# A change to a kernel

A Trainium2 kernel in Tile. Each change is traced through the code before it is run; then its result is given, and at the end why.

## The inputs

From the reference program:

~~~python
D_MODEL = 2048
BATCH = 1
SEQ = 256
DEPTH = 1
DEC_BATCH = 8
DEC_SEQ = 8
PAST_LEN = 2048
PAGE_SIZE = 128
MIX_WIDTH = D_MODEL
C_CONV = MIX_WIDTH // 2
CONV_WIDTH = 31
RWKV_HEAD_DIM = 64
RWKV_WIDTH = MIX_WIDTH - C_CONV
RWKV_HEADS = RWKV_WIDTH // RWKV_HEAD_DIM
DECAY_LORA = 96
A_LORA = 96
GATE_LORA = 256
N_RWKV_COLS = 3 * RWKV_WIDTH + DECAY_LORA + A_LORA + GATE_LORA
N_IN_COLS = 2 * C_CONV + N_RWKV_COLS
N_MEM = 256
XA_HEADS = 4
XA_HEAD_DIM = D_MODEL // XA_HEADS
D_FF = 11 * D_MODEL // 4
FFN_CONV_WIDTH = 3
RMS_EPS = 1e-6
LN_EPS = 1e-5
GN_EPS = 64e-5
kernel_name = 'hymba_conformer_rwkv7_convffn_xattn_step'
~~~

The reference program's inputs, by name, type and shape:

~~~text
x_prompt: float32 [1, 256, 2048]
x_sample: float32 [8, 8, 2048]
cache_mem_k: float32 [1, 8, 256, 4, 512]
cache_mem_v: float32 [1, 8, 256, 4, 512]
state_conv: float32 [1, 8, 30, 1024]
state_shift: float32 [1, 8, 3520]
state_wkv: float32 [1, 8, 16, 64, 64]
state_ffn: float32 [1, 8, 2, 11264]
mem_prompt: float32 [1, 256, 2048]
norm_mix_pre: float32 [1, 2048]
w_in: float32 [1, 2048, 5568]
conv_dw: float32 [1, 31, 1024]
conv_dw_b: float32 [1, 1024]
conv_ln_g: float32 [1, 1024]
conv_ln_b: float32 [1, 1024]
rwkv_mu: float32 [1, 3520]
w0: float32 [1, 1024]
w_lora: float32 [1, 96, 1024]
a0: float32 [1, 1024]
a_lora: float32 [1, 96, 1024]
g_lora: float32 [1, 256, 1024]
k_k: float32 [1, 1024]
k_a: float32 [1, 1024]
r_k: float32 [1, 1024]
ln_x_g: float32 [1, 1024]
ln_x_b: float32 [1, 1024]
w_out: float32 [1, 2048, 2048]
norm_mix_post: float32 [1, 2048]
norm_xa_pre: float32 [1, 2048]
norm_mem: float32 [1, 2048]
w_q: float32 [1, 2048, 2048]
w_k: float32 [1, 2048, 2048]
w_v: float32 [1, 2048, 2048]
w_o: float32 [1, 2048, 2048]
norm_xa_post: float32 [1, 2048]
norm_ffn_pre: float32 [1, 2048]
w_up: float32 [1, 2048, 11264]
ffn_dw: float32 [1, 3, 11264]
ffn_dw_b: float32 [1, 11264]
w_down: float32 [1, 5632, 2048]
norm_ffn_post: float32 [1, 2048]
~~~

## The kernel

This version passes the check below. Parts that the changes do not touch are left out, as marked.

~~~python
import math
from contextlib import ExitStack
import concourse.bass as bass
import concourse.tile as tile
from concourse import mybir
from concourse.masks import make_identity
from concourse._compat import with_exitstack
F32 = mybir.dt.float32
F16 = mybir.dt.float16
U8 = mybir.dt.uint8
AF = mybir.ActivationFunctionType
ALU = mybir.AluOpType
AX = mybir.AxisListType
PSUM = bass.MemoryType.PSUM
P = 128
NPR = 256
NB = 8
NT = 8
NS = NB * NT
T = NPR + NS
D = 2048
KD = D // P
# ... lines 23 to 25 left out
KF = FF // P
CW = 31
SX = 32.0
SW = 1024.0
INV = 1.0 / (SX * SW)
C1 = -0.5 * math.exp(-0.5)
RING = 1024
AHEAD = 1200
PRI = 3000
LAT = 1.2
CLAT = 20.0
# ... lines 37 to 53 stand in the diff
    id16 = cst.tile([P, P], F16, name="id16")
    V.tensor_copy(id16, ident)
    ones = cst.tile([P, P], F32, name="ones")
    V.memset(ones, 1.0)
    bones = cst.tile([P, P], F32, name="bones")
# ... lines 59 to 63 left out
    V.tensor_tensor(dsel, ident[:, 0:64], ident[:, 64:128], ALU.add)
# ... lines 65 to 68 left out
    LM = cst.tile([P, 7, 64], F16, name="LM")
    bmask = cst.tile([P, NB], F32, name="bmask")
    EM = cst.tile([P, 64], U8, name="EM")
    RM = cst.tile([P, 330], F16, name="RM")
# ... lines 73 to 76 left out
        G.affine_select(out=t, in_=t, compare_op=ALU.is_ge, fill=0.0, base=base, pattern=pattern, channel_multiplier=cm)
    vr = tc.alloc_tile_pool(name="vr", bufs=1)
    with tc.tile_pool(name="mk", bufs=1) as mk:
# ... lines 80 to 94 left out
        V.tensor_tensor(bmask, bm[:, 0], bm[:, 1], ALU.add)
# ... lines 96 to 107 left out
    vD_names = ["norm_mix_pre", "norm_mix_post", "norm_xa_pre", "norm_mem", "norm_xa_post", "norm_ffn_pre", "norm_ffn_post"]
    vR_names = ["conv_ln_g", "conv_ln_b", "conv_dw_b", "w0", "a0", "k_k", "k_a", "r_k", "ln_x_g", "ln_x_b"]
# ... lines 110 to 112 left out
    cdw = cst.tile([P, 8, CW], F32, name="cdw")
    stR = cst.tile([P, NB, 26], F32, name="stR")
    stL = cst.tile([96, NB, 2], F32, name="stL")
    def wpiece(src, k0, nk, segs):
        n = sum(c for _, c in segs) * nk
        with tc.high_priority(offset=AHEAD):
            raw = ring.tile([P, RING], F32, tag="raw", bufs=3, name="raw")
# ... lines 120 to 124 left out
            hi = ring.tile([P, RING], F16, tag="whi", bufs=3, name="whi")
# ... lines 126 to 129 left out
    def dense_steps(psum, src, KT, segs, mts, op, N, evac):
        tot = sum(c for _, c in segs)
        nk = RING // tot
        while KT % nk:
            nk -= 1
        accs = [psum.tile([P, 512], F32, tag="acc", name="acc", **({"bufs": 2} if psum is psA else {})) for _ in mts]
        for k0 in range(0, KT, nk):
            hi, lo = wpiece(src, k0, nk, segs)
            for mi, (sg, off, w) in enumerate(mts):
                base = sum(c for _, c in segs[:sg]) * nk
                for k in range(nk):
                    c = base + k * segs[sg][1] + off
                    kt = k0 + k
                    xh, xl = op(kt)
                    st = kt == 0
                    mm(accs[mi][:w, :N], hi[:, c:c + w], xh, st, False)
                    mm(accs[mi][:w, :N], hi[:, c:c + w], xl, False, False)
                    mm(accs[mi][:w, :N], lo[:, c:c + w], xh, False, kt == KT - 1)
                    yield
                if k0 + nk == KT:
                    r_ = evac(mi, accs[mi])
                    if r_ is not None:
                        yield from r_
    def dense(*a):
        for _ in dense_steps(*a):
            pass
    def opn(t):
        return lambda k: (t[:, k, 0, :], t[:, k, 1, :])
    def split(dh, dl, src, scale):
        A.activation(dh, src, AF.Copy, scale=scale)
        V.scalar_tensor_tensor(dl, src, scale, dh, ALU.mult, ALU.subtract)
    def norm_in(pool, psum, loads, gcol, op):
# ... lines 162 to 174 left out
        rs = pool.tile([P, 4], F32, tag="nrs", name="nrs")
# ... lines 176 to 192 left out
    opA = tc.alloc_tile_pool(name="opA", bufs=1, side="right")
    h1 = opA.tile([P, KD, 2, T], F16, tag="h", name="h1")
    rwmix = opA.tile([P, 8, 2, T], F16, name="rwmix")
    cvmix = opA.tile([P, 8, 2, T], F16, name="cvmix")
    cvs = opA.tile([P, 2, T], F32, name="cvs")
# ... lines 198 to 200 left out
            return psA.tile([P, 512], F32, tag="T", bufs=2, name=name)
        with tc.high_priority(offset=3 * AHEAD):
# ... lines 203 to 248 left out
    vD = {nm: vecD[:, 16 * n:16 * n + 16] for n, nm in enumerate(vD_names)}
    vR = {nm: vecR[:, 8 * n:8 * n + 8] for n, nm in enumerate(vR_names)}
# ... lines 251 to 257 left out
    ra = tc.alloc_tile_pool(name="ra", bufs=1, side="right", reuse_waits="tile")
    rb = tc.alloc_tile_pool(name="rb", bufs=2, side="right", reuse_waits="tile")
# ... lines 260 to 264 left out
    for t_ in ABs_ + AMs_ + AMss_ + BDs_:
# ... lines 266 to 269 left out
    def shift(acc, w, st, mu, shi, tag, pool=None):
# ... lines 271 to 298 left out
    def unit(nm, C):
        t_ = rb.tile([C, nm * C], F32, tag="GG" + ("p" if C == P else "s"), name="GG")
# ... lines 301 to 305 left out
        psT = psA.tile([P, 512], F32, tag="T", bufs=2, name="psT")
# ... lines 307 to 356 left out
    streams = []
    def spawn(g_):
        streams.append(Stream(g_))
        return streams[-1]
# ... lines 361 to 372 left out
    def drive(g_):
        for _ in g_:
            while step():
                pass
# ... lines 377 to 379 left out
    def until(cond):
        while not cond():
            idle()
    def join(*ss):
        while not all(s_.done for s_ in ss):
# ... lines 385 to 388 left out
    def sm(t_):
        return t_[:, 256:320].rearrange("p (b e) -> p b e", e=NT)
# ... lines 391 to 394 left out
    def prepare(i, r, k, v):
        c = slice(i, i + 1)
        lw = ra.tile([96, 2, P], F32, tag="lw", name="lw")
        with tc.high_priority(offset=AHEAD):
# ... lines 399 to 409 left out
        ps = etile("pss")
# ... lines 411 to 464 left out
        kt = rb.tile([P, T], F32, tag="kt", name="kt")
# ... lines 466 to 473 left out
        kh = ra.tile([P, 2, NS], F32, tag="kh", name="kh")
# ... lines 475 to 478 left out
        px = etile("px")
# ... lines 480 to 484 left out
        px = etile("px")
# ... lines 486 to 490 left out
        px = etile("px")
# ... lines 492 to 496 left out
    def pair(i, AR, bt, kt, bon, tvkb, ts_, pc):
# ... lines 498 to 549 left out
        _, (XR, SD) = yield from join(inv_, sst_)
# ... lines 551 to 609 left out
        def sample_part():
# ... lines 611 to 616 left out
            for q in range(2):
                G.tensor_tensor(kx[q], ts_[:, 1].unsqueeze(1).broadcast_to([P, 4, P]),
                                bmask[:, 4 * q:4 * q + 4].unsqueeze(2).broadcast_to([P, 4, P]), ALU.mult)
            yield from invert(AMS[:, 0], GGs, 2, 64, 3)
            yield from solve(64, 2, AMS[:, 1:4], GGs, ts_[0:64, 0], from_cache(0), from_cache(1))
            px = mtile("pSn")
            for q in range(2):
                for h in range(2):
                    hc = slice(64 * h, 64 * h + 64)
                    mm(px[hc, q * 256:(q + 1) * 256], ts_[:, 0, hc], kx[q][:, :, hc], True, True, True)
            for q in range(2):
                bq = slice(4 * q, 4 * q + 4)
                SN = ra.tile([P, 4, HD], F32, tag="SN", name="SN")
                V.tensor_tensor(SN, px[:, q * 256:(q + 1) * 256].rearrange("p (b j) -> p b j", j=HD), SD[:, bq], ALU.add)
                for h in range(2):
                    SP.dma_start(O[7][0][bq, 2 * i + h].rearrange("b i j -> i b j"), SN[64 * h:64 * h + 64])
        yield from join(spawn(prompt_part()), spawn(sample_part()))
        Y6 = Y.rearrange("p c (h f) -> p (c h) f", f=HD)
        st = rb.tile([P, 4, 6], F32, tag="st", name="st")
        V.tensor_reduce(st[:, 0, :], Y6, AX.X, ALU.add)
        V.tensor_scalar(st[:, 0, :], st[:, 0, :], 1.0 / HD, None, ALU.mult)
        V.tensor_tensor(Y6, Y6, st[:, 0, :].unsqueeze(2).broadcast_to([P, 6, HD]), ALU.subtract)
        y2 = ra.tile([P, 6, HD], F32, tag="y2", name="y2")
        A.activation(y2, Y6, AF.Square)
        V.tensor_reduce(st[:, 1, :], y2, AX.X, ALU.add)
        V.tensor_scalar(st[:, 2, :], st[:, 1, :], 1.0 / HD, 64e-5, ALU.mult, ALU.add)
        G.tensor_tensor(st[:, 3, :], st[:, 2, :], nhalf[:, 0:6], ALU.pow)
        V.tensor_tensor(Y6, Y6, st[:, 3, :].unsqueeze(2).broadcast_to([P, 6, HD]), ALU.mult)
        gw = ra.tile([P, 2, P], F32, tag="gw", name="gw")
        with tc.high_priority(offset=AHEAD):
            SP.dma_start(gw, I["g_lora"][0][:, i * P:(i + 1) * P].rearrange("(k p) c -> p k c", p=P))
# ... lines 648 to 653 left out
        px = mtile("pYt")
# ... lines 655 to 658 left out
        A.activation(yo, px[:, :T], AF.Identity, bias=vR["ln_x_b"][:, c], scale=vR["ln_x_g"][:, c])
        G.tensor_tensor(yo, yo, bon, ALU.add)
        G.tensor_tensor(yo, yo, g, ALU.mult)
        split(rwmix[:, i, 0, :], rwmix[:, i, 1, :], yo, SX)
    scf = I["state_conv"][0].rearrange("b j c -> (b j) c")
    pasts, tailed = [0], [0]
    def past(sc, GB):
        gs = GB[:, 286:590].rearrange("p (b e) -> p b e", e=38)
        yield 5.0
        px = mtile("pcs")
        for z in range(2):
            turn(px[:, z * 120:(z + 1) * 120], sc[:, z, :], ident[:120, :120])
        A.activation(gs[:, :, 0:30], px[:, 0:240].rearrange("p (b e) -> p b e", e=30), AF.Copy)
        pasts[0] += 1
    def tails(c, GB, gs):
        tl = ra.tile([P, NS], F32, tag="ctl", name="ctl")
        G.tensor_copy(tl.rearrange("p (b e) -> p b e", e=NT), gs[:, :, 30:38])
        yield CLAT
        px = mtile("pco")
        turn(px[0:30, 0:P], GB[:, 256:286], ident)
        turn(px[0:64, P:2 * P], tl, ident)
        co = ra.tile([64, 2, P], F32, tag="co", name="co")
        A.activation(co[0:30, 0, :], px[0:30, 0:P], AF.Copy)
        A.activation(co[:, 1, :], px[0:64, P:2 * P], AF.Copy)
        SP.dma_start(O[2][0, 0][:, c * P:(c + 1) * P], co[0:30, 0, :])
# ... lines 684 to 689 stand in the diff
            gate[mi] = acc
            if mi == 0:
                return
            th = ra.tile([P, T], F32, tag="cth", name="cth")
            A.activation(th, acc[:, :T], AF.Tanh, scale=0.5 * INV)
            ga = ra.tile([P, T], F32, tag="cga", name="cga")
            A.activation(ga, gate[0][:, :T], AF.Copy, scale=0.5 * INV)
            gs = GB[:, 286:590].rearrange("p (b e) -> p b e", e=38)
            until(lambda: pasts[0] > c)
# ... lines 699 to 713 stand in the diff
        for i in range(8):
            while (i // 2, i % 2) not in xs3 or i - hdone[0] > 2:
                yield 0.3
            x_ = xs3[i // 2, i % 2]
            got[i] = yield from prepare(i, x_["r"], x_["k"], x_["v"])
            edone[0] += 1
    def second_stage(par):
        for i in range(par, 8, 2):
            while i not in got:
                yield 0.3
            yield 1.0
            yield from pair(i, *got[i])
            hdone[0] += 1
    def columns(q):
        part = {0: {}, 1: {}}
        def ev(kind, t0):
            def f_(mi, acc):
                t_ = t0 + 2 * q + mi
                until(lambda: edone[0] >= 2 * q + mi - 1)
                part[mi][kind] = shift(acc, P, stR[:, :, t_], vRmu[:, t_:t_ + 1], t_, f"{kind}x")
                if len(part[mi]) == 3:
                    xs3[q, mi] = part[mi]
            return f_
        for kind, t0 in (("k", 8), ("r", 0), ("v", 16)):
# ... lines 738 to 744 stand in the diff
        with tc.high_priority(offset=AHEAD):
            SP.dma_start(sc, scf[:, c * P:(c + 1) * P].rearrange("(a r) c -> r a c", r=120))
        spawn(past(sc, GB))
        yield from dense_steps(psA, w_in, KD, [(c * P, P), (W + c * P, P)], [(0, 0, P), (1, 0, P)], opn(h1), T, conv_evac(c, GB))
    mst = cst.tile([P, 2, 8], F32, name="mst")
    def memo_steps():
        for j in range(2):
            for q in range(4):
                xm = ring.tile([P, RING], F32, tag="raw", bufs=3, name="xm")[:, 0:512]
                SP.dma_start(xm, I["mem_prompt"][0, j * P:(j + 1) * P, q * 512:(q + 1) * 512])
                jk = ring.tile([P, RING], F16, tag="whi", bufs=3, name="xj")[:, 0:512]
                A.activation(jk, xm, AF.Square, accum_out=mst[:, j, q:q + 1])
                px = psA.tile([P, 512], F32, tag="acc", bufs=2, name="pm")
                for z in range(4):
                    turn(px[:, z * P:(z + 1) * P], xm[:, z * P:(z + 1) * P], ident)
                clock[0] += 0.9
                yield
                for z in range(4):
                    f, cols = 4 * q + z, slice(j * P, (j + 1) * P)
# ... lines 764 to 766 left out
            V.tensor_reduce(mst[:, j, 4:5], mst[:, j, 0:4], AX.X, ALU.add)
            V.tensor_scalar(mst[:, j, 5:6], mst[:, j, 4:5], 1.0 / D, 1e-6, ALU.mult, ALU.add)
            G.tensor_tensor(mst[:, j, 6:7], mst[:, j, 5:6], nhalf[:, 0:1], ALU.pow)
            V.tensor_scalar(mst[:, j, 7:8], mst[:, j, 6:7], INV, None, ALU.mult)
    def mem_steps(src, dst):
        for n in range(4):
            accs = [psA.tile([P, 512], F32, tag="acc", name="acck", bufs=2) for _ in range(2)]
            for k0 in range(0, KD, 2):
                hi, lo = wpiece(src, k0, 2, [(n * 512, 512)])
                for j in range(2):
                    for k in range(2):
                        kt, c, cols = k0 + k, slice(k * 512, (k + 1) * 512), slice(j * P, (j + 1) * P)
                        mm(accs[j], memo[:, kt, 0, cols], hi[:, c], kt == 0, False)
                        mm(accs[j], memo[:, kt, 1, cols], hi[:, c], False, False)
                        mm(accs[j], memo[:, kt, 0, cols], lo[:, c], False, kt == KD - 1)
                        yield
            for j in range(2):
                kv = kvst[:, j]
                A.activation(kv, accs[j], AF.Copy, scale=mst[:, j, 7:8])
                SP.dma_start(dst[0, 0, j * P:(j + 1) * P, n, :], kv)
    def rstd_steps(psum, pool, ssum, n, eps, scale, tag):
        px = psum.tile([P, 512], F32, tag="x" if psum is psA else "m", name="prs", **({"bufs": 1} if psum is psA else {}))
        cols = (slice(0, 128), slice(128, 256), slice(192, 320))
        for j, cl in enumerate(cols):
            mm(px[:, 8 * j:8 * j + 1], ssum[:, cl], ones[:, 0:1], True, True)
        st = (cst if psum is psA else pool).tile([P, 2, 3], F32, tag="rst", bufs=1 if psum is psA else 2, name="rst")
        V.tensor_scalar(st[:, 0], px[:, 0:24:8], 1.0 / n, eps, ALU.mult, ALU.add)
        G.tensor_tensor(st[:, 1], st[:, 0], nhalf[:, 0:3], ALU.pow)
        if psum is psA:
            dg = ra.tile([P, 590], F32, tag="GB", bufs=2, name="rdg")[:, 0:3 * P].rearrange("p (j c) -> p j c", c=P)
        else:
            dg = pool.tile([P, 3, P], F32, tag="rdg", bufs=1, name="rdg")
        if scale != 1.0:
            V.tensor_scalar(st[:, 1], st[:, 1], scale, None, ALU.mult)
        V.tensor_tensor(dg, ident.unsqueeze(1).broadcast_to([P, 3, P]), st[:, 1].unsqueeze(2).broadcast_to([P, 3, P]), ALU.mult)
        yield 3.0
        px = psum.tile([P, 512], F32, tag="x" if psum is psA else "m", name="prb", **({"bufs": 1} if psum is psA else {}))
        mm(px[:, 0:128], ones, dg[:, 0], True, True)
        mm(px[:, 128:256], ones, dg[:, 1], True, True)
        mm(px[:, 256:320], ones, dg[:, 2, 64:128], True, True)
        if tag is None:
            return px[:, :T]
        rb_ = pool.tile([P, T], F32, tag=tag, bufs=1, name=tag)
        V.tensor_copy(rb_, px[:, :T])
        return rb_
    def rstd_all(*a):
        g_ = rstd_steps(*a)
        while True:
            try:
                next(g_)
            except StopIteration as e_:
                return e_.value
    def norm_conv():
        px = etile("pmu")
        mm(px[:, :T], ones, cvs[:, 0], True, True)
        mu = ra.tile([P, T], F32, tag="cth", name="mu")
        A.activation(mu, px[:, :T], AF.Copy, scale=1.0 / W)
        for c in range(8):
            cv = cvmix[:, c].rearrange("p y t -> p (y t)").bitcast(F32)
            V.tensor_tensor(cv, cv, mu, ALU.subtract)
            sq = ra.tile([P, 330], F32, tag="e", bufs=5, name="csq")[:, :T]
            A.activation(sq, cv, AF.Square)
            if c == 0:
                G.tensor_copy(cvs[:, 1], sq)
            else:
                G.tensor_tensor(cvs[:, 1], cvs[:, 1], sq, ALU.add)
        yield 12.0
        rl = yield from rstd_steps(psA, ra, cvs[:, 1], W, 1e-5, 1.0, "cga")
        hb = cst.tile([P, 2, 8], F32, name="hb")
        V.tensor_scalar(hb[:, 0], vR["conv_ln_g"], 0.5, None, ALU.mult)
        V.tensor_scalar(hb[:, 1], vR["conv_ln_b"], 0.5, None, ALU.mult)
        for c in range(8):
            cv = cvmix[:, c].rearrange("p y t -> p (y t)").bitcast(F32)
            y = ra.tile([P, 330], F32, tag="e", bufs=5, name="cy")[:, :T]
            V.tensor_tensor(y, cv, rl, ALU.mult)
            th = ra.tile([P, 330], F32, tag="e", bufs=5, name="cth2")[:, :T]
            A.activation(th, y, AF.Tanh, bias=hb[:, 1, c:c + 1], scale=hb[:, 0, c:c + 1])
            V.tensor_scalar(y, y, vR["conv_ln_g"][:, c:c + 1], vR["conv_ln_b"][:, c:c + 1], ALU.mult, ALU.add)
            V.scalar_tensor_tensor(y, th, 1.0, y, ALU.add, ALU.mult)
            split(cvmix[:, c, 0, :], cvmix[:, c, 1, :], y, 0.5 * SX)
    def new_shift():
        SP.dma_start(O[3][0][:, 0:CW - 1 - NT, :], I["state_conv"][0][:, NT:CW - 1, :])
        for n in range(3):
# ... lines 850 to 853 left out
            for q in range(3):
                b = 3 * n + q - 1
                dst = O[4][0, 0] if b < 0 else O[5][0, b]
                SP.dma_start(dst[0:3072].rearrange("(t p) -> t p", p=P), sh[24 * q:24 * q + 24, :])
            yield
        px = etile("pSh")
# ... lines 860 to 862 left out
        sh = ra.tile([P, 590], F32, tag="GB", bufs=2, name="shl")[0:9, 0:448]
        V.tensor_copy(sh, px[0:9, 0:448])
        SP.dma_start(O[4][0, :, 3072:3520], sh[0:1, :])
        SP.dma_start(O[5][0, :, 3072:3520], sh[1:9, :])
    def weights():
        for q in range(4):
            yield from columns(q)
            yield from conv_dense(2 * q)
            yield from conv_dense(2 * q + 1)
# ... lines 872 to 877 stand in the diff
    with tc.manual_schedule(engines={mybir.EngineType.PE}):
        for a_ in (first_stage(), second_stage(0), second_stage(1)):
            spawn(a_)
        drive(weights())
        hm_ = opA.tile([P, KD * 2 * T], F16, tag="h", name="memo")
        memo = hm_[:, 0:KD * 2 * NPR].rearrange("p (k y t) -> p k y t", y=2, t=NPR)
        kvst = hm_[:, KD * 2 * NPR:].bitcast(F32).rearrange("p (j c) -> p j c", c=512)
        drive(memory())
# ... lines 886 to 891 stand in the diff
    bw = tc.alloc_tile_pool(name="bw", bufs=2, reuse_waits="tile")
    xr = opB.tile([P, KD, T], F32, bufs=1, name="xr")
    def load_residual(xl):
        xp, xs_ = I["x_prompt"][0], I["x_sample"].rearrange("b t d -> (b t) d")
        for q in range(4):
            tl = []
            for j, (src, rows) in enumerate(((xp[0:128], 128), (xp[128:256], 128), (xs_, 64))):
                xt = xl.tile([P, 512], F32, tag=f"xt{j}", bufs=2, name="xt")
                SP.dma_start(xt[:rows], src[:, q * 512:(q + 1) * 512])
                tl.append((xt, rows))
            for z in range(4):
                px = psB.tile([P, 512], F32, tag="m", name="pxr")
# ... lines 904 to 908 left out
    def keep_in(mt):
        return lambda f, mi, acc: V.tensor_scalar(mt[:, f, :], acc[:, :T], INV, None, ALU.mult)
    def project(src, KT, op, store, ssum):
        def evac(f0):
            def f_(mi, acc):
                f = f0 + mi
                sq = bw.tile([P, T], F32, tag="bsq", name="bsq")
                A.activation(sq, acc[:, :T], AF.Square, scale=INV)
                store(f, mi, acc)
                if f == 0:
                    G.tensor_copy(ssum, sq)
                else:
                    (V if f > 11 else G).tensor_tensor(ssum, ssum, sq, ALU.add)
# ... lines 922 to 929 stand in the diff
            V.tensor_tensor(z, mt[:, f, :], rs, ALU.mult)
            V.scalar_tensor_tensor(xr[:, f, :], z, g_post[:, c], xr[:, f, :], ALU.mult, ALU.add)
            A.activation(hop[:, f, 0, :], xr[:, f, :], AF.Copy, scale=g_pre[:, c])
            V.scalar_tensor_tensor(hop[:, f, 1, :], xr[:, f, :], g_pre[:, c], hop[:, f, 0, :], ALU.mult, ALU.subtract)
            sq = bw.tile([P, T], F32, tag="bsq", name="bsq2")
            A.activation(sq, xr[:, f, :], AF.Square)
            if f == 0:
# ... lines 937 to 943 stand in the diff
    sums = opB.tile([P, 5, T], F32, bufs=1, name="sums")
    mt1 = opB.tile([P, KD, T], F32, tag="op", name="mt1")
    def mixop(kt):
        t_, c = (cvmix, kt) if kt < 8 else (rwmix, kt - 8)
        return t_[:, c, 0, :], t_[:, c, 1, :]
    qz = tc.alloc_tile_pool(name="qz", bufs=1, reuse_waits="tile")
    qs = qz.tile([P, KD, 2, 2, 160], F16, name="qs")
    atw = [qz.tile([P, 2, 2, 4, 160], F16, name=f"ats{g}") for g in range(2)]
    for t_ in [qs[:, 2 * f:2 * f + 2] for f in range(KD // 2)] + [t_[:, z] for t_ in atw for z in range(2)]:
        G.memset(t_, 0.0)
    with tc.tile_pool(name="xl", bufs=1, side="right", reuse_waits="tile") as xl:
        load_residual(xl)
    project(I["w_out"][0], KD, mixop, keep_in(mt1), sums[:, 0])
# ... lines 957 to 969 stand in the diff
                v_ = qf[:, 256 + 32 * g:288 + 32 * g].rearrange("p (b e) -> p b e", e=8)
                dh = qs[:, f, 0, g, :].rearrange("p (b e) -> p b e", e=40)[:, :, 0:8]
# ... lines 972 to 979 stand in the diff
    KC, VC = I["cache_mem_k"][0], I["cache_mem_v"][0]
    def load_kv(src, h):
        with tc.high_priority(offset=AHEAD):
            raw = at.tile([P, RING], F32, tag="kvr", bufs=KVR, name="rawkv")
            SP.dma_start(raw.rearrange("p (m d) -> p m d", d=512), src[:, h, :].rearrange("(m p) d -> p m d", p=P))
        return raw
    def keys(src, h):
        raw = load_kv(src, h)
        kh = at.tile([P, 4, NPR], F16, tag="kh", bufs=KVB, name="kh")
        kl = at.tile([P, 4, NPR], F16, tag="kl", bufs=KVB, name="kl")
        for z in range(2):
            px = psB.tile([P, 512], F32, tag="m", name="pk")
            for d in range(2):
                for m in range(2):
                    dc = m * 512 + (2 * z + d) * P
                    turn(px[:, d * 256 + m * P:d * 256 + (m + 1) * P], raw[:, dc:dc + P], ident)
# ... lines 996 to 1001 stand in the diff
        vh = at.tile([P, RING], F16, tag="kh", bufs=KVB, name="vh")
        vl = at.tile([P, RING], F16, tag="kl", bufs=KVB, name="vl")
        A.activation(vh, raw, AF.Copy, scale=SX)
        V.scalar_tensor_tensor(vl, raw, SX, vh, ALU.mult, ALU.subtract)
        return vh, vl
    def softmax(pv, n):
        s = at.tile([P, 4, 2], F32, tag="sst", bufs=2, name="sst")
        V.tensor_reduce(s[:, 0, 0:n], pv, AX.X, ALU.max)
        V.tensor_scalar(s[:, 1, 0:n], s[:, 0, 0:n], -SCL, None, ALU.mult)
        e = at.tile([P, 2, NPR], F32, tag="e", bufs=2, name="e")
        for j in range(n):
            A.activation(e[:, j], pv[:, j], AF.Exp, bias=s[:, 1, j:j + 1], scale=SCL, accum_out=s[:, 2, j:j + 1])
        V.reciprocal(s[:, 3, 0:n], s[:, 2, 0:n])
# ... lines 1015 to 1028 stand in the diff
                o_ = px[:, tt * 256:(tt + 1) * 256]
# ... lines 1030 to 1037 stand in the diff
                turn(px[:, m * 256 + tt * P:m * 256 + (tt + 1) * P], e[:, tt, m * P:(m + 1) * P], ident)
        ah = at.tile([P, 512], F16, tag="ah", bufs=2, name="ah")
# ... lines 1040 to 1048 stand in the diff
                    dc = slice(m * 512 + (2 * z + d) * P, m * 512 + (2 * z + d + 1) * P)
                    mc = slice(m * 256, (m + 1) * 256)
                    mm(o_, vh[:, dc], ah[:, mc], m == 0, False)
                    mm(o_, vl[:, dc], ah[:, mc], False, False)
                    mm(o_, vh[:, dc], al[:, mc], False, m == 1)
# ... lines 1054 to 1067 stand in the diff
            turn(px[:, m * P:(m + 1) * P], e[:, 0, m * P:(m + 1) * P], ident)
        for m in range(2):
            pv = px[:, m * P:(m + 1) * P].rearrange("p (h b e) -> p h b e", h=4, b=4)
            dh = ats[:, 0, m].rearrange("p h (b e) -> p h b e", e=40)[:, :, :, 0:8]
# ... lines 1072 to 1137 stand in the diff
    qz.release()
    fp = tc.alloc_tile_pool(name="fp", bufs=1, side="right", reuse_waits="tile")
    act = fp.tile([P, KF, 2, T], F16, name="act")
    fq = tc.alloc_tile_pool(name="fq", bufs=1, side="right", reuse_waits="tile")
    fdw = fq.tile([P, 4, 2 * KF], F32, name="fdw")
    stF = fq.tile([P, NB, 2, 2 * KF], F32, name="stF")
    nF = fq.tile([P, 9, 2, 2 * KF], F32, name="nF")
    for j in range(4):
        ld = fq.tile([88, P], F32, tag="fld", bufs=2, name="fld")
        src = I["ffn_dw"][0, j] if j < 3 else I["ffn_dw_b"][0]
        SP.dma_start(ld, src.rearrange("(t p) -> t p", p=P))
        px = psB.tile([P, 512], F32, tag="m", name="pfd")
# ... lines 1150 to 1152 left out
    sff = I["state_ffn"][0].rearrange("b j (t p) -> (b j t) p", p=P)
    for a in range(11):
        ld = fq.tile([P, P], F32, tag="fls", bufs=2, name="fls")
        SP.dma_start(ld, sff[a * P:(a + 1) * P, :])
        px = psB.tile([P, 512], F32, tag="m", name="pfs")
# ... lines 1158 to 1164 stand in the diff
            U = fq.tile([P, 338], F32, tag="U" + tg, bufs=2, name="U")
            us = U[:, 258:338].rearrange("p (b e) -> p b e", e=10)
            G.memset(U[:, 0:2], 0.0)
            G.tensor_copy(us[:, :, 0:2], stF[:, :, :, j])
            V.tensor_tensor(U[:, 2:258], acc[:, 0:256], rf[:, 0:256], ALU.mult)
            V.tensor_tensor(us[:, :, 2:10], sm(acc), sm(rf), ALU.mult)
# ... lines 1171 to 1174 left out
            for t_ in (1, 2):
                V.scalar_tensor_tensor(c, U[:, t_:t_ + 336], fdw[:, t_, j:j + 1], c, ALU.mult, ALU.add)
            return c
        def f_(mi, acc):
            accs[mi] = acc
# ... lines 1180 to 1183 left out
            cv = one(j + KF, accs[mi], "v")
            th = fq.tile([P, 336], F32, tag="fth", bufs=2, name="fth")
            A.activation(th, cu, AF.Tanh, scale=0.5)
            V.scalar_tensor_tensor(cu, th, 1.0, cu, ALU.add, ALU.mult)
            V.tensor_tensor(cu, cu, cv, ALU.mult)
            split(act[:, j, 0, 0:256], act[:, j, 1, 0:256], cu[:, 0:256], 0.5 * SX)
            cs = cu[:, 256:336].rearrange("p (b e) -> p b e", e=10)[:, :, 2:10]
            split(sm(act[:, j, 0]), sm(act[:, j, 1]), cs, 0.5 * SX)
        return f_
    for j0 in range(0, KF, 2):
        dense(psB, I["w_up"][0], KD, [(j0 * P, 256), (FF + j0 * P, 256)],
              [(0, 0, P), (0, P, P), (1, 0, P), (1, P, P)], opn(h3), T, ffn_evac(j0))
    nFf = nF.rearrange("p n j t -> p (n j) t")
    for z in range(18):
        px = psB.tile([P, 512], F32, tag="m", name="pnf")
# ... lines 1199 to 1201 left out
        dst = O[8][0, 0] if z < 2 else O[9][0, (z - 2) // 2]
        SP.dma_start(dst[z % 2].rearrange("(t p) -> t p", p=P), fo)
# ... lines 1204 to 1206 left out
    x01 = opB.tile([P, 2, D], F32, tag="op", name="x01")
    x2 = yo.tile([64, D], F32, name="x2")
    m01 = opB.tile([P, 2, D], F32, tag="op", name="m01")
    m2 = yo.tile([64, D], F32, name="m2")
    xtok, mtok = (x01[:, 0], x01[:, 1], x2), (m01[:, 0], m01[:, 1], m2)
    for q in range(4):
        for j in range(3):
            px = psB.tile([P, 512], F32, tag="m", name="pxt")
# ... lines 1215 to 1217 left out
    gpost = vD["norm_ffn_post"]
    pt_ = {}
    def turned(f, mi, acc):
        z = bw.tile([P, T], F32, tag="qf", name="mtf")
        V.tensor_scalar(z, acc[:, :T], gpost[:, f:f + 1], INV, ALU.mult, ALU.mult)
        for j in range(3):
            if mi == 0:
                pt_[j] = psB.tile([P, 512], F32, tag="m", name="pmt")
            turn(pt_[j][:rows[j], mi * P:(mi + 1) * P], z[:, j * P:j * P + rows[j]], ident)
            if mi == 3 and f < KD - 1:
                A.activation(mtok[j][:, (f - 3) * P:(f + 1) * P], pt_[j][:rows[j]], AF.Copy)
    project(I["w_down"][0], KF, opn(act), turned, sums[:, 4])
    px = psB.tile([P, 512], F32, tag="m", name="pfs")
    for j in range(3):
        mm(px[:rows[j], 8 * j:8 * j + 1], sums[:, 4, j * P:j * P + rows[j]], ones[:, 0:1], True, True)
    st = yo.tile([P, 2, 3], F32, name="yst")
    for pj, cj in ((P, slice(0, 2)), (64, slice(2, 3))):
        V.tensor_scalar(st[:pj, 0, cj], px[:pj, 0:24:8][:, cj], 1.0 / D, 1e-6, ALU.mult, ALU.add)
        G.tensor_tensor(st[:pj, 1, cj], st[:pj, 0, cj], nhalf[:pj, cj], ALU.pow)
    yp, ys = O[0][0], O[1].rearrange("b t d -> (b t) d")
    dst = (yp[0:128], yp[128:256], ys)
    for n in (3, 0, 1, 2):
        for j in range(3):
            nc_ = slice(n * 512, (n + 1) * 512)
            o_ = xtok[j][:, nc_]
            V.scalar_tensor_tensor(o_, pt_[j][:rows[j]] if n == 3 else mtok[j][:, nc_], st[:rows[j], 1, j:j + 1], o_, ALU.mult, ALU.add)
            SP.dma_start(dst[j][:, nc_], o_)
    yo.release()
    fp.release()
    bw.release()
    opB.release()
    psB.release()
_INS = ['x_prompt', 'x_sample', 'cache_mem_k', 'cache_mem_v', 'state_conv', 'state_shift', 'state_wkv', 'state_ffn',
        'mem_prompt', 'norm_mix_pre', 'w_in', 'conv_dw', 'conv_dw_b', 'conv_ln_g', 'conv_ln_b', 'rwkv_mu', 'w0',
        'w_lora', 'a0', 'a_lora', 'g_lora', 'k_k', 'k_a', 'r_k', 'ln_x_g', 'ln_x_b', 'w_out', 'norm_mix_post',
        'norm_xa_pre', 'norm_mem', 'w_q', 'w_k', 'w_v', 'w_o', 'norm_xa_post', 'norm_ffn_pre', 'w_up', 'ffn_dw',
# ... lines 1254 to 1257 left out
def kernel(**inputs):
    import numpy as _np
    import concourse.bacc as _bacc
    from concourse.bass_utils import run_bass_kernel_spmd as _run
    nc = _bacc.Bacc("TRN2", target_bir_lowering=False, num_devices=1)
    arrays, ins, outs = {}, {}, []
    for name in _INS:
        a = _np.ascontiguousarray(inputs[name])
        arrays[f"in_{name}_dram"] = a
# ... lines 1267 to 1273 stand in the diff
~~~

## The check

Each version is built for the chip and then run in the instruction-level simulator with its race detector on. The run must end, and the outputs must be finite and agree with the reference within bounds. A version can fail by a data race, a semaphore race, a deadlock, NaN or inf, wrong values, a read of memory that it has not written, or a refusal by the build. The simulator fills memory that was never written with NaN and refuses most reads of bytes that still belong to an earlier tile. Tile gives a tile its slot at its first write; tiles of one tag take their slots in the order in which the code first writes them, while other ready work may be reordered; a deadlock over slots is found when the kernel is built.

## Change 1, to the kernel above

~~~diff
--- before.py
+++ after.py
@@ -37,17 +37,17 @@
 KVB = 9
 KVR = 5
 @with_exitstack
-def hybrid_step_kernel(ctx: ExitStack, tc: tile.TileContext, I, O):
+def hybrid_step_kernel(ctx: ExitStack, tc: tile.TileContext, I, O, stop=None, dbg=None):
     nc = tc.nc
     V, A, G, TE, SP = nc.vector, nc.scalar, nc.gpsimd, nc.tensor, nc.sync
     cst = ctx.enter_context(tc.tile_pool(name="cst", bufs=1))
     ring = ctx.enter_context(tc.tile_pool(name="ring", bufs=1))
-    clock = [0.0]
-    def mm(out, lhsT, rhs, start, stop, skip=False):
-        TE.matmul(out, lhsT=lhsT, rhs=rhs, start=start, stop=stop, skip_group_check=skip)
-        clock[0] += math.prod(rhs.shape[1:]) * (4 if rhs.dtype == F32 else 1) / 2400.0
+    clock, pe = [0.0], [None]
+    def mm(out, lhsT, rhs, start, stop, skip=False, share=1):
+        pe[0] = TE.matmul(out, lhsT=lhsT, rhs=rhs, start=start, stop=stop, skip_group_check=skip)
+        clock[0] += math.prod(rhs.shape[1:]) * (4 if rhs.dtype == F32 else 1) / (2400.0 * share)
     def turn(out, in_, idn):
-        TE.transpose(out, in_, idn)
+        pe[0] = TE.transpose(out, in_, idn)
         clock[0] += in_.shape[0] / 1200.0
     ident = cst.tile([P, P], F32, name="ident")
     make_identity(nc, ident)
@@ -684,6 +684,28 @@
         for b in range(NB):
             SP.dma_start(O[3][0, b, CW - 1 - NT:CW - 1, c * P:(c + 1) * P], co[8 * b:8 * b + 8, 1, :])
         tailed[0] += 1
+    def late(ins):
+        tc.add_manual_dep(ins.ins, pe[0].ins.name, mybir.DependencyInfo(mybir.DependencyClass.NoSync, mybir.DependencyReason.DATA), reason="late")
+    def taps(c, GB, gs):
+        cv = cvmix[:, c].rearrange("p y t -> p (y t)").bitcast(F32)
+        n = 0
+        while cnext[0] < c:
+            yield 0.3
+        for j in range(CW):
+            for o_, i_ in ((cv[:, 0:256], lambda j: GB[:, j:j + 256]), (sm(cv), lambda j: gs[:, :, j:j + 8])):
+                if j == 0:
+                    late(V.tensor_scalar(o_, i_(0), cdw[:, c, 0:1], vR["conv_dw_b"][:, c:c + 1], ALU.mult, ALU.add))
+                else:
+                    late(V.scalar_tensor_tensor(o_, i_(j), cdw[:, c, j:j + 1], o_, ALU.mult, ALU.add))
+                n += 1
+                if n % 2 == 0:
+                    yield 0.6
+        cnext[0] += 1
+        if c == 0:
+            G.tensor_copy(cvs[:, 0], cv)
+        else:
+            G.tensor_tensor(cvs[:, 0], cvs[:, 0], cv, ALU.add)
+    cnext = [0]
     def conv_evac(c, GB):
         gate = {}
         def f_(mi, acc):
@@ -699,15 +721,7 @@
             V.scalar_tensor_tensor(GB[:, 30:286], th[:, 0:256], 1.0, ga[:, 0:256], ALU.add, ALU.mult)
             V.scalar_tensor_tensor(gs[:, :, 30:38], sm(th), 1.0, sm(ga), ALU.add, ALU.mult)
             spawn(tails(c, GB, gs))
-            cv = cvmix[:, c].rearrange("p y t -> p (y t)").bitcast(F32)
-            for o_, i_ in ((cv[:, 0:256], lambda j: GB[:, j:j + 256]), (sm(cv), lambda j: gs[:, :, j:j + 8])):
-                V.tensor_scalar(o_, i_(0), cdw[:, c, 0:1], vR["conv_dw_b"][:, c:c + 1], ALU.mult, ALU.add)
-                for j in range(1, CW):
-                    V.scalar_tensor_tensor(o_, i_(j), cdw[:, c, j:j + 1], o_, ALU.mult, ALU.add)
-            if c == 0:
-                G.tensor_copy(cvs[:, 0], cv)
-            else:
-                G.tensor_tensor(cvs[:, 0], cvs[:, 0], cv, ALU.add)
+            spawn(taps(c, GB, gs))
         return f_
     got, edone, hdone, xs3 = {}, [0], [0], {}
     def first_stage():
@@ -738,7 +752,7 @@
             c0 = W * 2 + t0 * P + q * 256
             yield from dense_steps(psA, w_in, KD, [(c0, 256)], [(0, 0, 128), (0, 128, 128)], opn(h1), T, ev(kind, t0))
     def conv_dense(c):
-        until(lambda: tailed[0] >= c - 1)
+        until(lambda: tailed[0] >= c - 1 and cnext[0] >= c - 1)
         GB = ra.tile([P, 590], F32, tag="GB", bufs=2, name="GB")
         G.memset(GB[:, 0:30], 0.0)
         sc = ra.tile([120, 2, P], F32, tag="sc", name="sc")
@@ -872,6 +886,7 @@
     def memory():
         yield from memo_steps()
         yield from mem_steps(I["w_k"][0], O[10])
+        until(lambda: cnext[0] == 8)
         spawn(norm_conv())
         spawn(new_shift())
         yield from mem_steps(I["w_v"][0], O[11])
@@ -886,6 +901,9 @@
         until(lambda: not streams)
     rb.release()
     ra.release()
+    if dbg is not None:
+        SP.dma_start(dbg["rwmix"], rwmix)
+        SP.dma_start(dbg["cvmix"], cvmix)
     psA.release()
     psB = tc.alloc_tile_pool(name="psB", bufs=4, space=PSUM)
     opB = tc.alloc_tile_pool(name="opB", bufs=2, reuse_waits="tile")
@@ -922,8 +940,9 @@
             return f_
         for n in range(4):
             dense(psB, src, KT, [(n * 512, 512)], [(0, z * P, P) for z in range(4)], op, T, evac(4 * n))
-    def residual(mt, ssum, g_post, g_pre, hop, ssum2):
-        rs = rstd_all(psB, bw, ssum, D, 1e-6, 1.0, None)
+    def residual(mt, ssum, g_post, g_pre, hop, ssum2, out):
+        yield 3.6
+        rs = yield from rstd_steps(psB, bw, ssum, D, 1e-6, 1.0, None)
         for f in range(KD):
             c = slice(f, f + 1)
             z = bw.tile([P, T], F32, tag="qf", name="rz")
@@ -937,7 +956,11 @@
                 G.tensor_copy(ssum2, sq)
             else:
                 G.tensor_tensor(ssum2, ssum2, sq, ALU.add)
-        return rstd_all(psB, bw, ssum2, D, 1e-6, INV, "rs2")
+        yield 2.3
+        out.append(None)
+        yield 21.0
+        out[0] = yield from rstd_steps(psB, bw, ssum2, D, 1e-6, INV, "rs2")
+        out.append(None)
     gpre = cst.tile([P, 2, KD], F32, name="gpre")
     V.tensor_scalar(gpre[:, 0], vD["norm_xa_pre"], SX, None, ALU.mult)
     V.tensor_scalar(gpre[:, 1], vD["norm_ffn_pre"], SX, None, ALU.mult)
@@ -957,13 +980,13 @@
     opA.release()
     at = tc.alloc_tile_pool(name="at", bufs=1, side="right", reuse_waits="tile")
     h2 = opB.tile([P, KD, 2, T], F16, tag="op", name="h2")
-    rq = residual(mt1, sums[:, 0], vD["norm_mix_post"], gpre[:, 0], h2, sums[:, 1])
-    qp = opB.tile([P, KD, 2, NPR], F16, tag="op", name="qp")
+    qdone, rqs = [0], []
     def q_evac(f0):
         def f_(mi, acc):
             f = f0 + mi
+            until(lambda: len(rqs) > 1)
             qf = bw.tile([P, T], F32, tag="qf", name="qf")
-            V.tensor_tensor(qf, acc[:, :T], rq, ALU.mult)
+            V.tensor_tensor(qf, acc[:, :T], rqs[0], ALU.mult)
             split(qp[:, f, 0, :], qp[:, f, 1, :], qf[:, 0:256], SX)
             A.activation(qf[:, 256:320], qf[:, 256:320], AF.Copy, scale=SX)
             for g in range(2):
@@ -972,8 +995,8 @@
                 dl = qs[:, f, 1, g, :].rearrange("p (b e) -> p b e", e=40)[:, :, 0:8]
                 G.tensor_copy(dh, v_)
                 G.tensor_tensor(dl, v_, dh, ALU.subtract)
+            qdone[0] += 1
         return f_
-    oop = opB.tile([P, KD, 2, T], F16, tag="op", name="oop")
     SCL = 1.0 / (SX * SX * math.sqrt(512.0))
     SA = 4096.0
     KO, VO = O[10][0, 0], O[11][0, 0]
@@ -996,6 +1019,7 @@
             pv = px.rearrange("p (d m) -> p d m", m=NPR)
             A.activation(kh[:, 2 * z:2 * z + 2], pv, AF.Copy, scale=SX)
             V.scalar_tensor_tensor(kl[:, 2 * z:2 * z + 2], pv, SX, kh[:, 2 * z:2 * z + 2], ALU.mult, ALU.subtract)
+            yield 0.6
         return kh, kl
     def values(src, h):
         raw = load_kv(src, h)
@@ -1015,14 +1039,13 @@
         for j in range(n):
             V.tensor_scalar(e[:, j], e[:, j], s[:, 3, j:j + 1], SA, ALU.mult, ALU.mult)
         return e
-    kvp, k0 = {}, []
-    for n in range(4):
-        dense(psB, I["w_q"][0], KD, [(n * 512, 512)], [(0, z * P, P) for z in range(4)], opn(h2), T, q_evac(4 * n))
-        k0 += [keys(KC[n // 2], h) for h in (2 * (n % 2), 2 * (n % 2) + 1)]
-    def prompt_scores(h):
-        kvp[h] = keys(KO, h), values(VO, h)
-        kh, kl = kvp[h][0]
-        px = psB.tile([P, 512], F32, tag="acc", name="psc")
+    def acc_bank(name):
+        return psB.tile([P, 512], F32, tag="acc", name=name)
+    def prompt_attention(h):
+        kh, kl = yield from keys(KO, h)
+        vh, vl = values(VO, h)
+        yield 1.0
+        px = acc_bank("psc")
         for tt in range(2):
             tc_ = slice(tt * P, (tt + 1) * P)
             for d in range(4):
@@ -1030,8 +1053,8 @@
                 mm(o_, qp[:, 4 * h + d, 0, tc_], kh[:, d], d == 0, False)
                 mm(o_, qp[:, 4 * h + d, 1, tc_], kh[:, d], False, False)
                 mm(o_, qp[:, 4 * h + d, 0, tc_], kl[:, d], False, d == 3)
-        return softmax(px.rearrange("p (t m) -> p t m", m=NPR), 2)
-    def prompt_values(h, e):
+        e = softmax(px.rearrange("p (t m) -> p t m", m=NPR), 2)
+        yield 4.5
         px = psB.tile([P, 512], F32, tag="m", name="pat")
         for m in range(2):
             for tt in range(2):
@@ -1040,9 +1063,9 @@
         al = at.tile([P, 512], F16, tag="al", bufs=2, name="al")
         A.activation(ah, px, AF.Copy)
         V.tensor_tensor(al, px, ah, ALU.subtract)
-        vh, vl = kvp[h][1]
+        yield 1.8
         for z in range(2):
-            px = psB.tile([P, 512], F32, tag="acc", name="pav")
+            px = acc_bank("pav")
             for d in range(2):
                 o_ = px[:, d * 256:(d + 1) * 256]
                 for m in range(2):
@@ -1054,14 +1077,15 @@
             for d in range(2):
                 f = 4 * h + 2 * z + d
                 split(oop[:, f, 0, 0:256], oop[:, f, 1, 0:256], px[:, d * 256:(d + 1) * 256], 1.0 / SA)
-    def sample_scores(g, b, pss, kt=None):
-        kt = kt or [keys(KC[4 * g + b], h) for h in range(4)]
+            yield 0.6
+    TILES = [(hh, g) for hh in range(2) for g in range(2)]
+    def sample_scores(hp, b, pss, kt):
         bc = slice(32 * b, 32 * b + 32)
         for d in range(4):
             for z in range(3):
-                for h in range(4):
-                    mm(pss[32 * h:32 * h + 32, 0:256], qs[:, 4 * h + d, 1 if z == 1 else 0, g, bc],
-                       kt[h][1 if z == 2 else 0][:, d], b == 0 and d == 0 and z == 0, b == 3 and d == 3 and z == 2)
+                for j, (hh, g) in enumerate(TILES):
+                    mm(pss[32 * j:32 * j + 32, 0:256], qs[:, 4 * (2 * hp + hh) + d, 1 if z == 1 else 0, g, bc],
+                       kt[j][1 if z == 2 else 0][:, d], b == 0 and d == 0 and z == 0, b == 3 and d == 3 and z == 2, share=4)
     def sample_weights(e, ats):
         px = psB.tile([P, 512], F32, tag="m", name="pas")
         for m in range(2):
@@ -1072,66 +1096,83 @@
             dl = ats[:, 1, m].rearrange("p h (b e) -> p h b e", e=40)[:, :, :, 0:8]
             A.activation(dh, pv, AF.Copy)
             V.tensor_tensor(dl, pv, dh, ALU.subtract)
-        return ats
-    def sample_values(g, b, ats, pos):
-        vt = [values(VC[4 * g + b], h) for h in range(4)]
+    def sample_values(b, ats, pos, vt):
         bc = slice(32 * b, 32 * b + 32)
         for m in range(2):
             for z in range(3):
-                for h in range(4):
-                    mm(pos[32 * h:32 * h + 32, :], ats[:, 1 if z == 1 else 0, m, h, bc],
-                       vt[h][1 if z == 2 else 0][:, m * 512:(m + 1) * 512],
-                       b == 0 and m == 0 and z == 0, b == 3 and m == 1 and z == 2)
-    def sample_out(g, pos):
+                for j in range(4):
+                    mm(pos[32 * j:32 * j + 32, :], ats[:, 1 if z == 1 else 0, m, j, bc],
+                       vt[j][1 if z == 2 else 0][:, m * 512:(m + 1) * 512],
+                       b == 0 and m == 0 and z == 0, b == 3 and m == 1 and z == 2, share=4)
+    def sample_out(hp, pos):
         os_ = at.tile([P, 512], F32, tag="os", bufs=2, name="os_")
         A.activation(os_, pos, AF.Copy, scale=1.0 / SA)
+        yield 1.2
         px = psB.tile([P, 512], F32, tag="m", name="pot")
         for d in range(4):
             turn(px[:, d * P:(d + 1) * P], os_[:, d * P:(d + 1) * P], ident)
         for d in range(4):
-            pv = px[:, d * P:(d + 1) * P].rearrange("p (h t) -> p h t", h=4)
-            oc = slice(256 + 32 * g, 288 + 32 * g)
-            dh, dl = oop[:, d::4, 0, oc], oop[:, d::4, 1, oc]
+            pv = px[:, d * P:(d + 1) * P].rearrange("p (h t) -> p h t", h=2)
+            f = slice(8 * hp + d, 8 * hp + d + 5, 4)
+            dh, dl = oop[:, f, 0, 256:320], oop[:, f, 1, 256:320]
             A.activation(dh, pv, AF.Copy)
             V.tensor_tensor(dl, pv, dh, ALU.subtract)
-    def acc_bank(name):
-        return psB.tile([P, 512], F32, tag="acc", name=name)
-    pss = [None, None]
-    pos, ats, ep = [None, None], [None, None], {}
-    pss[0] = acc_bank("pss")
-    sample_scores(0, 0, pss[0], k0[0:4])
-    sample_scores(0, 1, pss[0], k0[4:8])
-    ep[0] = prompt_scores(0)
-    sample_scores(0, 2, pss[0])
-    sample_scores(0, 3, pss[0])
-    e0 = softmax(pss[0][:, 0:256].unsqueeze(1), 1)
-    prompt_values(0, ep[0])
-    ep[1] = prompt_scores(1)
-    ats[0] = sample_weights(e0, atw[0])
-    pos[0] = acc_bank("pos")
-    sample_values(0, 0, ats[0], pos[0])
-    prompt_values(1, ep[1])
-    sample_values(0, 1, ats[0], pos[0])
-    pss[1] = acc_bank("pss")
-    sample_scores(1, 0, pss[1])
-    sample_values(0, 2, ats[0], pos[0])
-    sample_scores(1, 1, pss[1])
-    sample_values(0, 3, ats[0], pos[0])
-    sample_out(0, pos[0])
-    sample_scores(1, 2, pss[1])
-    ep[2] = prompt_scores(2)
-    sample_scores(1, 3, pss[1])
-    e1 = softmax(pss[1][:, 0:256].unsqueeze(1), 1)
-    prompt_values(2, ep[2])
-    ep[3] = prompt_scores(3)
-    ats[1] = sample_weights(e1, atw[1])
-    pos[1] = acc_bank("pos")
-    sample_values(1, 0, ats[1], pos[1])
-    sample_values(1, 1, ats[1], pos[1])
-    prompt_values(3, ep[3])
-    sample_values(1, 2, ats[1], pos[1])
-    sample_values(1, 3, ats[1], pos[1])
-    sample_out(1, pos[1])
+    late_ = [False]
+    def sample_attention():
+        kt = {}
+        def ktiles(hp, b):
+            kt[hp, b] = []
+            for hh, g in TILES:
+                kt[hp, b].append((yield from keys(KC[4 * g + b], 2 * hp + hh)))
+        def vtiles(hp, b):
+            return [values(VC[4 * g + b], 2 * hp + hh) for hh, g in TILES]
+        yield from ktiles(0, 0)
+        yield from ktiles(0, 1)
+        for hp in range(2):
+            while qdone[0] < 8 * hp + 8:
+                yield 0.5
+            late_[0] = hp == 1
+            yield 1.5
+            pss = acc_bank("pss")
+            for b in range(4):
+                if b == 3:
+                    yield 1.5
+                sample_scores(hp, b, pss, kt[hp, b])
+                if b < 2:
+                    yield
+                    yield from ktiles(hp, b + 2)
+            e = softmax(pss[:, 0:256].unsqueeze(1), 1)
+            yield 3.0
+            sample_weights(e, atw[hp])
+            vt = vtiles(hp, 0)
+            yield 2.0
+            pos = acc_bank("pos")
+            for b in range(4):
+                sample_values(b, atw[hp], pos, vt)
+                if b < 3:
+                    vt = vtiles(hp, b + 1)
+                    yield 0.8
+                if hp == 0 and b in (0, 2):
+                    yield from ktiles(1, b // 2)
+            yield from sample_out(hp, pos)
+    def prompts():
+        for h in range(4):
+            while not late_[0]:
+                yield 0.5
+            yield from prompt_attention(h)
+    mt2 = []
+    with tc.manual_schedule(engines={mybir.EngineType.PE}):
+        sa_ = spawn(sample_attention())
+        pa_ = spawn(prompts())
+        rq_ = spawn(residual(mt1, sums[:, 0], vD["norm_mix_post"], gpre[:, 0], h2, sums[:, 1], rqs))
+        until(lambda: len(rqs) > 0)
+        qp = opB.tile([P, KD, 2, NPR], F16, tag="op", name="qp")
+        oop = opB.tile([P, KD, 2, T], F16, tag="op", name="oop")
+        for n in range(2):
+            drive(dense_steps(psB, I["w_q"][0], KD, [(n * 512, 512)], [(0, z * P, P) for z in range(4)], opn(h2), T, q_evac(4 * n)))
+        for n in range(4, 8):
+            drive(dense_steps(psB, I["w_q"][0], KD, [(n * 256, 256)], [(0, z * P, P) for z in range(2)], opn(h2), T, q_evac(2 * n)))
+        until(lambda: not streams)
     mt2 = opB.tile([P, KD, T], F32, tag="op", name="mt2")
     project(I["w_o"][0], KD, opn(oop), keep_in(mt2), sums[:, 2])
     at.release()
@@ -1158,7 +1199,10 @@
         turn(px[:, 0:P], ld, ident)
         A.activation(stFf[:, a * P:(a + 1) * P], px[:, 0:P], AF.Copy)
     h3 = opB.tile([P, KD, 2, T], F16, tag="op", name="h3")
-    rf = residual(mt2, sums[:, 2], vD["norm_xa_post"], gpre[:, 1], h3, sums[:, 3])
+    rfs = []
+    for _ in residual(mt2, sums[:, 2], vD["norm_xa_post"], gpre[:, 1], h3, sums[:, 3], rfs):
+        pass
+    rf = rfs[0]
     def ffn_evac(j0):
         accs = {}
         def one(j, acc, tg):
@@ -1267,7 +1311,7 @@
         ins[name] = nc.dram_tensor(f"in_{name}_dram", a.shape, mybir.dt.from_np(a.dtype), kind="ExternalInput").ap()
     for i, shape in enumerate(_OUTS):
         outs.append(nc.dram_tensor(f"out_{i}_dram", shape, F32, kind="ExternalOutput").ap())
-    with tile.TileContext(nc, schedule_with_timeline_sim=True) as tc:
+    with tile.TileContext(nc) as tc:
         hybrid_step_kernel(tc, ins, outs)
     r = _run(nc, [arrays], core_ids=[0])
     return tuple(r.results[0][f"out_{i}_dram"] for i in range(len(_OUTS)))
~~~

### Trace

1. Hunks in order.
- Signature, `mm`, `turn`: `stop`, `dbg`, `share`; the last PE instruction is kept in `pe[0]`.
- `late`, `taps`, `cnext`: convolution taps become a stream over `cvmix`, `GB`, `cvs`, with NoSync edges.
- `conv_evac`, `conv_dense`, `memory`: spawn `taps`, gate on `cnext`.
- `dbg` DMAs, off by default.
- `residual`: a generator with an `out` list; psB tag "m".
- `q_evac`: gated on `rqs`; counts `qdone`; `qp`, `oop` (opB tag "op", 2 slots) are created later.
- `keys`: a yield per half. `prompt_attention` merges scores and values.
- Sample attention: tiles become (head of pair, g); tags "kh"/"kl" (KVB = 9), "kvr" (KVR = 5), "acc" and "m" (4 banks each).
- Driver: streams under `manual_schedule` for PE; w_q as 2 groups of 512 and 4 of 256.
- `rf` taken from `rfs[0]`; timeline simulation off.

2. Taps. Does `taps(c)` read a `GB` given away? `GB` has bufs=2, and `conv_dense(c)` runs `until(lambda: tailed[0] >= c - 1 and cnext[0] >= c - 1)`. For c=0 and 1 nothing blocks; c=2 needs `cnext` at 1, so tile 0's taps are emitted; c=7 needs 6. Each stream starts with `while cnext[0] < c`, so tile order holds. For j=0 both column ranges are written by `tensor_scalar`, then j=1..30 accumulate. `cvs[:, 0]` is copied at c=0 and added afterwards; `norm_conv` is spawned after `until(lambda: cnext[0] == 8)`. `cnext` rises before the `cvs` instruction, but no yield lies between them, so emission order is right. `cnext` is defined before any call. These are closed. The `late` edges point back to an already emitted PE instruction; that PE instruction precedes the tap in emission, so no backward edge arises from this line alone.

3. `residual` and `rqs`. The first `out.append(None)` makes length 1 and lets the main line create `qp`; then `out[0] = ...` and a second append make length 2, which `q_evac` awaits before reading `rqs[0]`. For `rfs` the loop runs to its end and `rfs[0]` is the "rs2" tile. With tag None the returned PSUM tile holds one "m" bank through the f loop, leaving three. Values arrive before use.

4. Tag "op", 2 slots: `mt1`, `h2`, `qp`, `oop`. `qp` takes `mt1`'s slot after the f loop's reads. `oop` must wait for `h2`, which is read by every w_q matmul. `sample_out(0, pos)` writes `oop` with ScalarE and may be emitted before w_q ends. Does PE stall? Only one "m" bank (`pot`) is held, and hp=1 then waits on `while qdone[0] < 8 * hp + 8` with 16; the remaining w_q matmuls use "acc" only. They finish, `h2` is freed and the write goes on. No cycle here.

5. Indices. n=4..7 with `q_evac(2 * n)` gives f = 8..15, and column n*256 = 1024 is f=8. In `sample_out`, hp=1, d=3: `slice(11, 16, 4)` gives 11 and 15, which are heads 2 and 3. Rows 32j with j = (hh, g) make h=2 blocks of 64 tokens, matching columns 256:320. Four "acc" banks: a w_q group of 256 holds 2, `pss` or `pos` one; prompts start only when `late_` is true, after `qdone` is 16. Closed.

6. Tags "kh"/"kl", 9 slots shared by `keys` and `values`. Scores for hp=0: (0,0) and (0,1) hold 8. After `sample_scores` b=0, `ktiles(0,2)` brings four while (0,0)'s four become free: 8 again. b=1 with (0,3): 8 likewise. After b=3 all are free.

7. The values loop, hp=0, counted in live tiles:
- before it: `vt0` = 4.
- b=0: `sample_values(0)` frees `vt0` once run; `vt1` = 4; then `ktiles(1, 0)` = 4. Live 8. kt(1,0) is read only by `sample_scores` of hp=1, far later.
- b=1: `sample_values(1)` frees `vt1`; `vt2` = 4. Live 8.
- b=2: `sample_values(2)` frees `vt2`; `vt = vtiles(hp, b + 1)` gives `vt3` = 4. Live 8. Then `if hp == 0 and b in (0, 2): yield from ktiles(1, b // 2)` asks for four more: 12 against 9.
- b=3: `sample_values(3)` would free `vt3`, but it is emitted after `ktiles(1, 1)`.

8. Can the shortage wait itself out? The block is under `tc.manual_schedule(engines={mybir.EngineType.PE})`, so PE takes the emitted order: the transposes of `ktiles(1,1)` stand before the matmuls of `sample_values(3)`. Each `keys` call transposes into two "m" tiles, evacuated into kh and kl.
- Key 0 takes the ninth slot; its two banks drain.
- Key 1 finds no kh slot: its two banks stay full.
- Key 2: two further banks stay full. All 4 "m" banks are held.
- Key 3: the first `turn(px[...])` needs a fifth bank.
PE stands at that transpose. The bank is released by an evacuation waiting on a kh slot; that slot is released by `sample_values(3)` (vt3) or by hp=1's scores (kt(1,0)), both behind on PE.

9. Could another user free a slot? `prompts` waits for `late_`, set only at hp=1, so no prompt tile lives here; extra "m" tiles of other streams would only bring the stall earlier. First writes of one tag follow code order, so nothing jumps ahead either. Running w_q steps between the yields does not change this generator's order. Could "kl" differ? It has the same 9 and the same count. The cycle closes regardless of timing.

10. Weighing. No wrong index or unordered access turned up in steps 2 to 5. The 12-against-9 demand at b=2 is certain on every schedule that keeps PE order, and the slot cycle is met when the kernel is built. The forecast is a deadlock over the kh/kl slots and the "m" banks.

Verdict before the run: it deadlocks (chance of passing: 6 in 100).

### Result

The version deadlocked.

~~~text
DeadlockException: Deadlock detected!
Tile kh_12201 (needed by I-12208, InstActivation from kernel.py::1020) is waiting for a slot of tag 'kh' (without tag= or offset=, a tile's tag is its name) of pool 'at' (bufs=9); all of that tag's slots are held by kh_11925, kh_11955, kh_11991, kh_12021, kh_12165, vh_12135, vh_12141, vh_12147, vh_12153.
Tile pk_12289 (needed by I-12290, InstMatmult from kernel.py::50) is waiting for a slot of tag 'm' of pool 'psB' (bufs=4); all of that tag's slots are held by pk_12203, pk_12216, pk_12242, pk_12255.
Tile whi_12425 (needed by I-12427, InstActivation from kernel.py::127) is waiting for a slot of tag 'whi' (without tag= or offset=, a tile's tag is its name) of pool 'ring' (bufs=3); all of that tag's slots are held by whi_12278, whi_12352, whi_12395.
Tile raw_13500 (needed by I-13501, InstDMACopy from kernel.py::122) is waiting for a slot of tag 'raw' (without tag= or offset=, a tile's tag is its name) of pool 'ring' (bufs=3); all of that tag's slots are held by raw_12423, raw_13440, raw_13470.
Tile rawkv_12614 (needed by I-12615, InstDMACopy from kernel.py::1007) is waiting for a slot of tag 'kvr' of pool 'at' (bufs=5); all of that tag's slots are held by rawkv_12285, rawkv_12471, rawkv_12538, rawkv_12578, rawkv_12596.
If the tiles on a line above must be live at the same time, raise bufs= for their tag or give some of them another tag.
  line 1314, in kernel: with tile.TileContext(nc) as tc:
~~~

## Trying a fix

Steps 7 and 8 found it: tag 'kh' (bufs=9) is held by four vh tiles, `vt3`, and five kh tiles, so kh_12201 waits while pk_12289 wants a fifth 'm' bank. The repair issues `ktiles(1, 1)` after `sample_values` of b=3; more bufs would cost SBUF.

~~~diff
--- before.py
+++ after.py
@@ -1153,5 +1153,5 @@
                     vt = vtiles(hp, b + 1)
                     yield 0.8
-                if hp == 0 and b in (0, 2):
+                if hp == 0 and b in (0, 3):
                     yield from ktiles(1, b // 2)
             yield from sample_out(hp, pos)
~~~

At b=3 the readers of `vt3` stand ahead of the new transposes, so live tiles are 8 of 9, and 3 // 2 still names b=1. The risk lies in hp=1: eight sample tiles plus a prompt's kh and vh make 10. The prompt's score matmuls free its kh before PE needs its vh, and a waiting key holds only two 'm' banks, so no cycle is expected. Wrong values hidden behind the build failure remain possible. Chance of passing: 83 in 100.

The patched version passed the check.

The run confirms that building and running with `ktiles(1, 1)` after the last hp=0 `sample_values` gives no deadlock, race or wrong value in the simulator; the patched version was not run on a chip. The patch cures the fault. It moves the transposes of that key prefetch behind the value matmuls of b=3 in the PE order. The demand of ten tiles in hp=1 stays as written; the pass covers only the order in which this build emitted it.

## Why change 1 failed

The rule that decides comes from the code and the message: under a fixed PE order, the tiles that are needed before a tag's next release in that order must fit its slots. Before the change, `sample_scores` and `sample_values` loaded their own four tiles and read them in the same call, and `k0` held eight keys at most ahead of its readers, so these groups fitted nine slots.

On a chip. The build stops while the instructions are being ordered, so no program exists and nothing reaches a chip.

The trace in hindsight. Step 7 decided it by the count at b=2, and step 8 followed the shortage to the "m" banks; the message bears both out. It also settles step 9's question whether another user frees a slot: the nine holders are all sample-attention tiles. Steps 2 to 5 closed `taps`, `rqs`, tag "op" and the indices. The patched version leaves those lines alone and passed, which agrees with them. No second fault showed.

To carry over. When tiles are prefetched from a shared tag under a fixed PE order, count the live tiles at every prefetch up to the next emitted release, and compare with `bufs`, including prefetches for a later loop trip. A count above `bufs` is only a wait when a release comes earlier in the order than the first instruction that needs the waiting tile or a buffer which that wait keeps full; it is a deadlock when every such release comes later, as at b=2.
